# A change to a kernel

A Trainium2 kernel in raw Bass. Each change is traced through the code before it is run; then its result is given, and at the end why.

## The inputs

From the reference program:

~~~python
D_MODEL = 1024
BATCH = 1
SEQ = 256
DEPTH = 1
CHUNK = 64
SG_BLOCK = 128
A_WIDTH = 1024
A_GROUPS = 8
A_GROUP_DIM = A_WIDTH // A_GROUPS
B_WIDTH = 1024
B_GROUPS = 8
CONV_WIDTH = 3
D_FF = 4 * D_MODEL
N_BRANCHES = 2
EPS = 1e-6
IN_COLS = 2 * A_WIDTH + 3 * B_WIDTH + N_BRANCHES * D_MODEL
DEPTH_2 = 2
Q_BLOCK = 128
ROPE_THETA = 500000.0
NORM_EPS = 1e-6
N_MIXERS = 2
DA_HEADS = 8
DA_HEAD_DIM = D_MODEL // (2 * DA_HEADS)
DA_ROT = DA_HEAD_DIM // 4
MLA_HEADS = 16
MLA_Q_RANK = 384
MLA_KV_RANK = 256
MLA_NOPE = 64
MLA_ROPE = 32
MLA_V = 64
FFN_HIDDEN = 2816
N_DA_LAYERS = (DEPTH_2 + N_MIXERS - 1) // N_MIXERS
N_MLA_LAYERS = DEPTH_2 // N_MIXERS
_drawn_inputs = setup_inputs
def setup_inputs(seed=0):
    out = dict(first_inputs(seed))
    for name, value in second_inputs(seed + 1).items():
        if name != "x":
            out[name + "_2"] = value
    return out
def setup_inputs(seed=0):
    import zlib
    import numpy as np
    out = dict(_drawn_inputs(seed))
    spreads = {}
    factors = {'b_gate': 8.0,
     'attn_norm_g_2': 5.714,
     'ffn_norm_g_2': 7.228,
     'da_lam_q1_2': 8.0,
     'da_lam_k1_2': 3.233,
     'da_lam_q2_2': 2.768,
     'da_subln_g_2': 7.923,
     'mla_q_norm_g_2': 25.026,
     'mla_kv_norm_g_2': 30.852,
     'ffn_conv_b_2': 6.789,
     'final_norm_g_2': 32.211}
    for name, (base, spread) in spreads.items():
        noise = np.random.default_rng([zlib.crc32(name.encode()), seed]).standard_normal(out[name].shape)
        drawn = base * np.exp(spread * noise) if base else spread * noise
        out[name] = __import__('jax').numpy.asarray(drawn.astype(out[name].dtype))
    for name, factor in factors.items():
        out[name] = (out[name] * factor).astype(out[name].dtype)
    return out
~~~

## The kernel

This version passes the check below. Parts that the changes do not touch are left out, as marked.

~~~python
from contextlib import ExitStack
import concourse.bass as bass
from concourse import mybir
import numpy as np
ALU = mybir.AluOpType
ACT = mybir.ActivationFunctionType
AX = mybir.AxisListType
F32 = mybir.dt.float32
F32R = mybir.dt.float32r
P = 128
SEQ = 256
TT = SEQ // P
# ... lines 13 to 21 left out
DA_HEADS, DA_DIM = 8, 64
DA_ROT = DA_DIM // 4
LAMBDA_INIT = 0.2
MLA_HEADS, NOPE, ROPE, MLA_V = 16, 64, 32, 64
Q_RANK, KV_RANK = 384, 256
HEAD = NOPE + ROPE
THETA = 500000.0
RING = 4
RAW = 2
LEAD = 2
SLOT = 2048
PAIR = 2 * P
# ... lines 34 to 54 left out
N_UKV = N_MLA + 3
N_UQ = N_UKV + 2
N_WO2 = N_UQ + 8
N_FFN1 = N_WO2 + 4
N_END = N_FFN1 + 2 * FB
PLAIN = [n for n in range(N_END) if n < N_FF or N_MLA <= n < N_UKV or N_UQ <= n < N_FFN1]
def bank_of(n):
    return n % 2 if N_UQ <= n < N_WO2 else n % RING
def uses(n, bank=None):
    bank = bank_of(n) if bank is None else bank
    return sum(1 for m in PLAIN if m < n and bank_of(m) == bank)
# ... lines 66 to 71 left out
def chunk_words(n):
    n0 = gated_stage(n)
    if n0 is not None:
        return D if is_down(n - n0) else KT * PAIR
    if n == N_MLA:
        return KT * (Q_RANK + KV_RANK + ROPE - 2 * PAIR)
    if N_UQ <= n < N_WO2:
        return Q_RANK // P * PAIR
    return SLOT
def gated_stage(n):
    return next((n0 for n0 in (N_FFN0, N_FFN1) if n0 <= n < n0 + 2 * FB), None)
def raw_slot(n):
    n0 = gated_stage(n)
    return n % RAW if n0 is None else n % RAW + RAW * ((n - n0) % 4 // 2)
def loads(n):
    n0 = gated_stage(n)
    if N_UQ <= n < N_WO2:
# ... lines 89 to 128 left out
MIX, FF, QKV, FFN0, MLA, FFN1, FINAL = range(7)
# ... lines 130 to 148 left out
def build(nc, a, out):
    ctx = ExitStack()
    with ctx:
# ... lines 152 to 160 left out
        lat = sb("lat", [P, 5, 2, SEQ], F32R)
        zT = lat[:, 0:4, :, :].rearrange("p (a b) h s -> p a b h s", a=2)
# ... lines 163 to 168 left out
        ones = {w: sb(f"ones_{w}", [P, P]) for w in (D, Q_RANK, KV_RANK)}
# ... lines 170 to 187 left out
        scaled = sb("scaled", [P, SEQ])
# ... lines 189 to 211 left out
        q_sb = sb("q_sb", [P, MLA_HEADS, SEQ], F32, base_two)
# ... lines 213 to 221 left out
        raw_more = q_sb[:].rearrange("p (s a) b -> p s (a b)", s=RAW)
# ... lines 223 to 226 left out
        psum = ctx.enter_context(nc.psum_tensor("psum", [P, 8, 2, SEQ], F32))
        ups, up = psum[:, 0:2], [psum[:, 0], psum[:, 1]]
        bank = [psum[:, 2], psum[:, 3], psum[:, 6], psum[:, 7]]
        py, px = psum[:, 4], psum[:, 5]
# ... lines 231 to 235 left out
        bank_free = [sem(f"bank_free{b}") for b in range(RING)]
# ... lines 237 to 286 left out
        K0 = DA_HEADS
        def rows_bank(step, t):
            return up[t] if step == 0 else bank[ROWS_BANK[step][t]]
        def da_out_bank(c):
            return (bank[1], bank[3], up[0], up[1])[c]
        def out_bank(p):
            return bank[0] if p == 7 else bank[3]
# ... lines 294 to 305 left out
        def _(sp):
# ... lines 307 to 314 left out
            def load(n, src, i=0):
                _, kts, cols = src.shape
                dst = landing(n)[:, 0:kts * cols].rearrange("p (t c) -> p t c", c=cols)
# ... lines 318 to 320 left out
            def slot_free(n, i=0):
                if not isinstance(i, int):
                    sp.wait_ge(lo_ready, i * RING + (n - (RAW if gated_stage(n) is None else 2 * RAW) + 1))
                elif raw_before(n) is not None:
# ... lines 325 to 350 left out
            for name, rows in VEC_ROWS[1:]:
# ... lines 352 to 354 left out
                elif len(v.shape) == 2:
# ... lines 356 to 358 left out
                sp.dma_start(vec_rows[COL[name]:COL[name] + rows, 0, :], src).then_inc(vec_landed, 16)
# ... lines 360 to 424 left out
            for l, n0 in ((0, N_FFN0), (1, N_FFN1)):
                if l == 1:
# ... lines 427 to 431 left out
                    for c in range(8):
                        load_uq(N_UQ + c, w_uq[:, :, c * 2 * HEAD:(c + 1) * 2 * HEAD])
                    load_square(N_WO2, w_o2)
# ... lines 435 to 447 left out
        def _(pe):
            mm = nc.tensor.matmul
            def weight(n, part, cols, kt, c0, m):
                return whl[:, n % RING, part, kt * cols + c0:kt * cols + c0 + m]
# ... lines 452 to 463 left out
            def take(n, i=0):
                pe.wait_ge(lo_ready, i * RING + (n + 1))
                if not (isinstance(i, int) and uses(n) + i == 0):
                    pe.wait_ge(bank_free[bank_of(n)], i + uses(n))
                return bank[bank_of(n)]
            def project(n, src, i=0, cols=PAIR, blocks=((0, P), (P, P)), kts=KT, first=None, half=None):
                b = take(n, i) if half in (None, 0) else bank[bank_of(n)]
                order = [(j, kt) for j in range(len(blocks)) for kt in range(kts) if half in (None, j)]
                if first is not None:
                    order.sort(key=lambda at: at[1])
                for j, kt in order:
                    if first is not None and j == 0:
                        first(kt)
                    c0, m = blocks[j]
                    last = columns(b[0:m, j, :], n, cols, kt, c0, m, hi_lo(src, kt),
                                   j == 0 and kt == 0, kt == kts - 1)
                if half in (None, 1):
                    last.then_inc(chunk_used, 1)
            def project_tokens(n, src, first=None, half=None):
                b = take(n) if half in (None, 0) and n >= N_MIX else bank[bank_of(n)]
# ... lines 484 to 506 left out
            def turn_reciprocal(half, bank):
                for t in range(TT):
                    last = nc.tensor.transpose(bank[:, 1, t * P:(t + 1) * P], rstd[:, half, t * P:(t + 1) * P], ident)
# ... lines 510 to 512 left out
            nc.tensor.transpose(bank[3][:, 0, 0:KT], vec_rows[0:KT, 0, :], ident[0:KT, 0:KT]).then_inc(mix_turned, 1)
# ... lines 514 to 524 left out
            turn_x(bank, vtok, 0, None)
            pe.wait_ge(xn_ready, 2)
            turn_x(bank, vtok, 1, xn_turned)
# ... lines 528 to 531 left out
            def v_rows(n):
                order = [(t, at) for t in range(TT) for at in range(KT // 2)]
                for t, at in order:
# ... lines 535 to 541 left out
                    w_hi, w_lo = [weight(n, part, 2 * PAIR, at, 0, 2 * PAIR) for part in range(2)]
                    last = tokens(flat(bank[n // 2 * 2 + t]), n, w_hi, w_lo, hi_lo(hT, kt), t, kt == 0, kt == KT - 1)
# ... lines 544 to 548 left out
            def turn_vectors():
# ... lines 550 to 552 left out
                for v, rows in enumerate(VEC_TILES):
                    last = nc.tensor.transpose(pyf[:, VEC_AT[v]:VEC_AT[v] + rows], vec_rows[0:rows, v, :],
                                               ident[0:rows, 0:rows])
# ... lines 556 to 563 left out
            def mixer(i, spatial=False):
                for s in range(4):
# ... lines 566 to 571 left out
                    project(N_MIX + s, hT, i)
# ... lines 573 to 585 left out
            with pe.Fori(0, 4) as i:
                project(N_GATE, hT, i)
                pe.wait_ge(a_ready, 4)
                project(N_GATE + 1, aT, i)
                project(N_GATE + 2, hT, i)
                pe.wait_ge(c_ready, 4)
                project(N_GATE + 3, cT, i)
# ... lines 593 to 595 left out
            def project_square(n0, src, first):
                for c in range(4):
                    project(n0 + c, src, first=first if c == 0 else None)
            def ffn(l, n0, units, kts, k):
# ... lines 600 to 619 left out
                def token_sum(t, half):
                    return bank[2 * t + half].rearrange("p a b -> p (a b)")
                def down_tokens(j, m, q, i=0):
# ... lines 623 to 627 left out
                    for t in range(TT):
                        for half in range(2):
                            w_hi, w_lo = [weight(n, part, D, 0, half * D // 2, D // 2) for part in range(2)]
# ... lines 631 to 634 left out
                def down_unit(j, m, q, i=0):
# ... lines 636 to 642 left out
                    for blk in range(KT):
                        for kt in range(kts):
                            z = zT[:, q, kt + late_z(l, j, units), :, :]
                            last = columns(bank[blk // 2][:, blk % 2, :], n, D, kt, blk * P, P,
                                           (z[:, 0, :], z[:, 1, :]),
                                           begin and kt == 0 and blk % 2 == 0, end and kt == kts - 1)
# ... lines 649 to 678 left out
            def mean_rows():
                pe.wait_ge(ss_ready, sum(SUMS[:QKV]) + 1)
# ... lines 681 to 684 left out
            def rows(step, h, ts=range(TT), ats=range(KT // 2), by_tile=False):
                n = N_DA + 2 * step + h
                order = [(t, at) for t in ts for at in ats]
                if by_tile:
                    order.sort(key=lambda o: o[1])
                for t, at in order:
                    kt = h * (KT // 2) + at
                    if t == 0 and at == 0:
                        pe.wait_ge(lo_ready, n + 1)
                    if kt == 0 and step >= 2:
                        pe.wait_ge(rows_read, 2 * step + t - 2)
                    if step == 0 and t == 0:
                        pe.wait_ge(h_ready, KT * QKV + kt + 1)
                    if step == 0 and t == 1 and kt == 0:
                        pe.wait_ge(ffs[0]["up_read"], FF_UNITS)
                    w_hi, w_lo = [weight(n, part, 2 * PAIR, at, 0, 2 * PAIR) for part in range(2)]
                    last = tokens(flat(rows_bank(step, t)), n, w_hi, w_lo, hi_lo(hT, kt), t, kt == 0, kt == KT - 1)
                    if t == 0 and kt == KT - 1:
                        last.then_inc(rows_first, 1)
                    if t == TT - 1 and at == KT // 2 - 1:
                        last.then_inc(chunk_used, 1)
            def turn_rows(x, t):
# ... lines 707 to 709 left out
                for i in range(4):
                    last = nc.tensor.transpose(flat(bank[3])[:, i * P:(i + 1) * P], qk_rows[x % 2][:, t, i * P:(i + 1) * P],
# ... lines 712 to 732 left out
            def da_scores(h):
# ... lines 734 to 736 left out
                part = [slice(c * DA_DIM, (c + 1) * DA_DIM) for c in range(2)]
                scores(up, [q_sb[r, h, :] for r in part], [k_sb[r, K0 + h, :] for r in part])
            def da_turn(h):
                if h == 0:
                    pe.wait_ge(std_ready, sum(SUMS[:QKV + 1]))
# ... lines 742 to 756 left out
            def wo(c, kts):
                n = N_WO + 2 * (kts[0] // 4) + c // 2
                pe.wait_ge(lo_ready, n + 1)
                if kts[0] == 0:
                    pe.wait_ge(*((rows_read, 11), (rows_read, 12), (om_ready, 2), (om_ready, 2))[c])
                for kt in kts:
                    pe.wait_ge(om_ready, kt // 2 + 1)
                    for blk in range(2):
                        last = columns(bank[WO_BANK[c]][:, blk, :], n, 2 * PAIR, kt % 4, (c % 2 * 2 + blk) * P, P,
                                       hi_lo(mT, kt), kt == 0 and blk == 0, kt == KT - 1)
                if kts[-1] % 4 == 3 and c % 2 == 1:
                    last.then_inc(chunk_used, 1)
                elif kts[-1] == KT - 1:
                    last.then_inc(wo_done, 1)
            early, late = range(0, 2), range(2, 4)
            rows(0, 0, by_tile=True)
            rows(0, 1, (0,))
            mean_rows()
            rows(0, 1, (1,))
            rows(1, 0, (0,))
# ... lines 777 to 787 stand in the diff
            rows(2, 1, (0,))
            da_scores(0)
            rows(2, 1, (1,))
            rows(3, 0, (0,))
            da_scores(1)
            da_turn(0)
            rows(3, 0, (1,))
            da_weigh(0)
            rows(3, 1, (0,))
            da_scores(2)
            da_turn(1)
            rows(3, 1, (1,))
            da_weigh(1)
            rows(4, 0, (0,))
            turn_rows(2, 0)
            da_scores(3)
            da_turn(2)
            rows(4, 0, (1,))
            turn_rows(2, 1)
            da_weigh(2)
            rows(4, 1, (0,))
            da_turn(3)
            rows(4, 1, (1,))
            da_weigh(3)
            rows(5, 0, (0,))
            turn_rows(3, 0)
            rows(5, 0, (1,))
            turn_rows(3, 1)
            da_outputs(0)
            rows(5, 1, (0,), early)
            da_scores(4)
            da_outputs(1)
            rows(5, 1, (0,), late)
            rows(5, 1, (1,), early)
            da_scores(5)
            rows(5, 1, (1,), late)
# ... lines 824 to 849 left out
            project(N_MLA, hT, cols=160, blocks=((0, P), (64, HEAD)), first=h_tile(MLA))
            mean(MLA)
            project(N_MLA + 1, hT)
            project(N_MLA + 2, hT)
# ... lines 854 to 859 left out
            pe.wait_ge(bank_free[N_MLA % RING], uses(N_MLA) + 1)
# ... lines 861 to 863 left out
            for c in range(2):
                n = N_UKV + c
                pe.wait_ge(lo_ready, n + 1)
                for b in range(RING):
                    if c == 0:
                        pe.wait_ge(bank_free[b], uses(N_UKV, b))
                    else:
                        pe.wait_ge(k_read, b + 1)
                    for j in range(2):
                        for kt in range(2):
                            last = columns(bank[b][0:HEAD, j, :], n, D, kt, (2 * b + j) * P, HEAD,
                                           hi_lo(lat, 3 + kt), j == 0 and kt == 0, kt == 1)
# ... lines 876 to 880 left out
                for t in range(TT):
# ... lines 882 to 885 left out
                    for kt in range(2):
                        w_hi, w_lo = [whl[:, n % RING, part, kt * D:(kt + 1) * D].rearrange(
                            "p (h s e) -> p h s e", s=2, e=MLA_V)[:, :, 1, :] for part in range(2)]
                        last = tokens(up[t][:], n, w_hi, w_lo, hi_lo(lat, 3 + kt), t, kt == 0, kt == 1)
# ... lines 890 to 893 left out
                if c == 0:
                    pe.wait_ge(r_read, 1)
                    latent_mean(0, Q_RANK, (sq[1][:, 0, :], sq[2][:, 0, :], sq[2][:, 1, :]), 3)
            def mla_scores(p):
                n = N_UQ + p
                pe.wait_ge(bank_free[bank_of(n)], uses(n) + 1)
                if p == 0:
                    pe.wait_ge(v_read, 4)
                    pe.wait_ge(kpe_spread, 1)
                else:
                    pe.wait_ge(prob_ready, DA_HEADS + p)
                pair = range(2 * p, 2 * p + 2)
                scores(up, [q_sb[:, h, :] for h in pair], [k_sb[:, h, :] for h in pair])
            def mla_turn(p):
                pe.wait_ge(prob_ready, DA_HEADS + p + 1)
                turn(prob[:, p % 2], DA_HEADS + p)
            def mla_weigh(p):
                if p > 0:
                    pe.wait_ge(ov_read, p)
                pe.wait_ge(turn_read, DA_HEADS + p + 1)
# ... lines 914 to 917 left out
                pe.wait_ge(ov_read, p + 1)
                if 0 < p < 7:
                    pe.wait_ge(om_ready, 4 + p)
                for t in range(TT):
                    last = nc.tensor.transpose(out_bank(p)[:, p % 2, t * P:(t + 1) * P], otok[:, t, p * P:(p + 1) * P], ident)
                last.then_inc(o_turned, 1)
            def part(n, kts):
                b = take(n) if 0 in kts else bank[bank_of(n)]
                for kt in kts:
                    om_block(kt)
                    for blk in range(2):
                        last = columns(b[:, blk, :], n, PAIR, kt, blk * P, P, hi_lo(mT, kt),
                                       kt == 0 and blk == 0, kt == KT - 1)
                if KT - 1 in kts:
# ... lines 932 to 950 stand in the diff
            part(N_WO2, range(4, 6))
            mla_weigh(7)
            mla_outputs(6)
            mla_outputs(7)
            part(N_WO2 + 1, range(0, 6))
            part(N_WO2, range(6, 8))
            part(N_WO2 + 1, range(6, 8))
            project(N_WO2 + 2, mT)
            project(N_WO2 + 3, mT)
            ffn(2, N_FFN1, FB, 1, FFN1)
        @block.scalar
        def _(act):
            step = Steps(act, act_step)
            fn = nc.scalar.activation
            def split_hi(n, i=0):
                if isinstance(i, int):
                    n, i = n + i * RING, 0
                if n >= N_END:
                    return
                slot, w = n % RING, chunk_words(n)
                act.wait_ge(landed[raw_slot(n)], i * landed_per_pass(n) + landed_count(n))
                if not (isinstance(i, int) and n + i * RING < RING):
                    act.wait_ge(chunk_used, i * RING + (n - RING + 1))
                fn(whl[:, slot, 0, 0:w], landing(n)[:, 0:w], ACT.Copy).then_inc(hi_ready, 1)
# ... lines 975 to 980 left out
            def deviation(k, half=0):
                if k != FINAL and half == 0:
                    fn(eps[:, 1:2], eps[:, 0:1], ACT.Sqrt)
                act.wait_ge(mean_ready, sum(SUMS[:k]) + half + 1)
                both = k == QKV and half == 0
                fn(std[:, half, :], px[:, half, :], ACT.Sqrt,
                   bias=eps[:, 2:3] if both else eps[:, 0:1]).then_inc(std_ready, 1)
# ... lines 988 to 991 left out
            def round_h(kt):
                act.wait_ge(xn_turned, kt // 2 + 1)
                fn(hT[:, kt, 0, :], bank[kt // 2][:, kt % 2, :], ACT.Identity, scale=mix_g[:, kt:kt + 1]).then_inc(h_hi, 1)
# ... lines 995 to 1023 left out
            def take_v(g, t):
# ... lines 1025 to 1028 left out
                fn(vtok[:, t, 2 * g * PAIR:2 * (g + 1) * PAIR], bank[2 * g + t][:].rearrange("p a b -> p (a b)"),
                   ACT.Gelu).then_inc(bank_free[2 * g + t], 1)
            for c in range(4):
                n = N_V + c
                if n + LEAD < N_MIX:
                    split_hi_half(n + LEAD, 0)
                    split_hi_half(n + LEAD, 1)
                else:
                    split_hi(n + LEAD)
# ... lines 1038 to 1041 left out
            for t in range(TT):
                take_v(1, t)
                act.wait_ge(bank_free[t], 1)
                act.wait_ge(bank_free[2 + t], 1)
# ... lines 1046 to 1050 left out
            def mixer(i):
                n = N_MIX
                split_hi(n + LEAD, i)
                free_wait(n, i)
                if not (isinstance(i, int) and i == 0):
                    act.wait_ge(bank_free[2], i + uses(n + 2))
                fn(t_act[:, 1, :, :], bank[0][:], ACT.Copy).then_inc(bank_free[0], 1)
                split_hi(n + 1 + LEAD, i)
                split_hi(n + 2 + LEAD, i)
                act.wait_ge(bank_free[2], i + (uses(n + 2) + 1))
                fn(cT[:, bass.ds(i * 2, 2), 0, :], t_dve[:, 1, :, :], ACT.Copy).then_inc(c_hi, 1)
                split_hi(n + 3 + LEAD, i)
# ... lines 1063 to 1065 left out
                fn(t_act[:, 0, :, :], bank[3][:], ACT.Gelu).then_inc(bank_free[3], 1)
# ... lines 1067 to 1070 left out
            fn(final_g[:, KT:2 * KT], final_g[:, 0:KT], ACT.Sqrt)
            act.wait_ge(lam_sum, 1)
            fn(lam[:, 2:4], lam[:, 0:2], ACT.Exp).then_inc(lam_exp, 1)
            with act.Fori(1, 4) as i:
                mixer(i)
            with act.Fori(0, 4) as i:
                for s in range(4):
                    n = N_GATE + s
                    split_hi(n + LEAD, i)
                    if s % 2 == 0:
                        free_wait(n, i)
                        for b in range(2):
                            ins = fn(t_act[:, s // 2, b, :], bank[s][:, b, :], ACT.Sigmoid,
                                     bias=vcol[:, bass.ds(i * 2 + (COL["b_gate"] + KT * (s // 2) + b), 1)])
                        ins.then_inc(bank_free[s], 1)
# ... lines 1086 to 1101 stand in the diff
                conv = lambda tap, b, j: vcol[:, bass.ds(j + (conv_col(l - 1, tap) + FB * b), 1)]
                def unit(j, m, i=0, ahead=None):
                    q = j % 2 if isinstance(j, int) else (m // 2 + 1) % 2
                    if ahead is None:
                        ahead = (m + 3, m + 4) if l == 0 else (m + 4, m + 5)
                    def split(k):
                        if k < len(ahead):
                            split_hi(n0 + ahead[k], i)
                    if l == 0:
                        split(0)
                        split(1)
                    else:
                        last = isinstance(j, int) and j == units - 1
                        act.wait_ge(f["up_read"], j + 1)
                        for b in range(2):
# ... lines 1117 to 1124 stand in the diff
                    late = late_z(l, j, units)
                    if m > 1 and not late:
                        act.wait_ge(chunk_used, i * RING + (n0 + m + 2))
                    if l == 0:
# ... lines 1129 to 1136 stand in the diff
                deviation(k)
                if l > 0:
                    split_hi(n0 + 3)
                    fn(eps[:, 3:4], eps[:, 0:1], ACT.Silu)
                unit(0, 0, ahead=(3,) if l == 0 else (4,))
                unit(1, 1, ahead=(4,) if l == 0 else (5,))
                unit(2, 2)
                passes = units // 2 - 2
                whole = passes if l == 0 else passes - 2
                with act.Fori(0, whole) as i:
                    unit(i * 2 + 3, 4, i)
                    unit(i * 2 + 4, 6, i)
                for i in range(whole, passes):
                    unit(i * 2 + 3, 4, i)
                    unit(i * 2 + 4, 6, i)
                if l == 0:
                    unit(units - 1, 2 * units - 4)
                    split_hi(n0 + 2 * units + 1)
# ... lines 1155 to 1158 left out
                else:
                    for c in range(4):
                        act.wait_ge(f["x_done"], c + 1)
                        round_x(c, gain)
                        if k + 1 != QKV:
# ... lines 1164 to 1169 left out
            def exponentials(h, g, banks):
                act.wait_ge(neg_max, g + 1)
                if h >= 2:
                    if g < DA_HEADS:
# ... lines 1174 to 1210 left out
            def deviation_rows():
                fn(eps[:, 1:2], eps[:, 0:1], ACT.Sqrt)
                act.wait_ge(mean_ready, sum(SUMS[:QKV]) + 1)
# ... lines 1214 to 1229 left out
                fn(to, rows_bank(step, t)[:].rearrange("p a b -> p (a b)"), ACT.Copy, scale=scale).then_inc(rows_read, 1)
            def take_columns(x, t):
                act.wait_ge(rows_turned, 2 * x + t + 1)
                at = 4 * (x // 2)
                to = q_sb[:, at:at + 4, :] if x % 2 == 0 else k_sb[:, K0 + at:K0 + at + 4, :]
                fn(to[:, :, t * P:(t + 1) * P], bank[3][:].rearrange("p a (b c) -> p (a b) c", c=P),
                   ACT.Copy).then_inc(turned_read, 1)
            n = N_DA + LEAD
            split_hi(n)
            deviation_rows()
            split_hi(n + 1)
            take_rows(0, 0)
            take_rows(0, 1)
            split_hi(n + 2)
            take_columns(0, 0)
# ... lines 1245 to 1253 stand in the diff
            fn(eps[:, 3:4], eps[:, 0:1], ACT.Exp)
            take_rows(2, 0)
            exponentials(0, 0, up)
            take_rows(2, 1)
            split_hi(n + 6)
            take_turned(0)
            exponentials(1, 1, up)
            split_hi(n + 7)
            take_turned(1)
            take_rows(3, 0)
            exponentials(2, 2, up)
            take_rows(3, 1)
            split_hi(n + 8)
            output_squares(0)
            take_columns(2, 0)
# ... lines 1269 to 1271 left out
            split_hi(n + 9)
# ... lines 1273 to 1276 left out
            split_hi(n + 10)
# ... lines 1278 to 1280 left out
            split_hi(n + 11)
# ... lines 1282 to 1287 left out
            split_hi(n + 12)
# ... lines 1289 to 1291 left out
            split_hi(n + 13)
            take_turned(5)
            exponentials(6, 6, up)
            split_hi(n + 14)
# ... lines 1296 to 1301 left out
            split_hi(n + 15)
# ... lines 1303 to 1310 left out
            def latent(s):
                act.wait_ge(bank_free[(N_MLA + s) % RING], uses(N_MLA + s) + 1)
                for k in LATENTS[s]:
                    fn(lat[:, k, 0, :], hf[:, k, :], ACT.Identity, scale=latent_gain(k)).then_inc(lat_hi, 1)
# ... lines 1315 to 1322 left out
            split_hi(N_MLA + LEAD)
            deviation(MLA)
            latent(0)
            split_hi(N_MLA + 1 + LEAD)
            latent(1)
            split_hi(N_MLA + 2 + LEAD)
            latent_deviation(1, 0)
            latent(2)
            for c in range(2):
                split_hi(N_UKV + c + LEAD)
                if c == 1:
                    latent_deviation(0, 1)
                if c == 0:
                    take_reciprocal(1)
                for t in range(TT):
                    if t == 0:
                        act.wait_ge(kv_done, 5 * c + 5)
                    else:
                        free_wait(N_UKV + c)
# ... lines 1342 to 1347 stand in the diff
            for c in range(9):
                proj, sc, tn, _, ot = [lag <= c < 8 + lag for lag in range(5)]
                if ot:
                    pair_turned_out(c - 4)
                if sc:
# ... lines 1353 to 1359 stand in the diff
            pair_turned_out(6)
            pair_turned_out(7)
            square_stage(N_WO2, column("ffn_norm_g_2", KT), LEAD + 1)
            ffn(2, N_FFN1, FB, FFN1)
            y_flat = t_act[:].rearrange("p a b c -> p (a b c)")
            for t in range(TT):
                if t == 0:
                    act.wait_ge(y_sum, 1)
                else:
                    act.wait_ge(chunk_used, N_END)
                    act.wait_ge(y_sq, t)
                fn(y_flat, psum[:, 2 + 4 * t:4 + 4 * t].rearrange("p c a b -> p (c a b)"), ACT.Square,
                   accum_out=ystat[:, 0, t:t + 1]).then_inc(y_sq, 1)
                act.wait_ge(y_sq, t + 1)
                fn(ystat[:, 1, t:t + 1], ystat[:, 0, t:t + 1], ACT.Sqrt, bias=eps[:, 0:1], scale=1.0 / D).then_inc(y_std, 1)
        @block.gpsimd
        def _(pool):
            pool.wait_ge(kpe_ready, 1)
            rows = slice(NOPE, P)
            for h in range(MLA_HEADS):
                ins = nc.gpsimd.tensor_copy(k_sb[rows, h, :], hf[rows, 6, :])
            ins.then_inc(kpe_spread, 1)
        @block.vector
        def _(dve):
# ... lines 1384 to 1386 left out
            def split_lo(n, i=0):
                if isinstance(i, int):
                    n, i = n + i * RING, 0
                if n >= N_END:
                    return
                slot, w = n % RING, chunk_words(n)
                dve.wait_ge(hi_ready, i * RING + (n + 1))
                tt(whl[:, slot, 1, 0:w], landing(n)[:, 0:w], whl[:, slot, 0, 0:w].bitcast(F32),
                   ALU.subtract).then_inc(lo_ready, 1)
            def chunk_wait(n, i=0):
                dve.wait_ge(chunk_used, i * RING + (n + 1))
# ... lines 1398 to 1414 left out
            def sum_x_gain():
# ... lines 1416 to 1419 left out
                dve.wait_ge(sq_ready, sum(SQUARES[:QKV]) + 1)
# ... lines 1421 to 1428 left out
            def over_blocks(row):
                return row.unsqueeze(1).broadcast_to([row.shape[0], 2, SEQ])
# ... lines 1431 to 1438 left out
            def rest_h(kt):
                dve.wait_ge(h_hi, kt // 2 * 2 + 2)
                stt(hT[:, kt, 1, :], bank[kt // 2][:, kt % 2, :], mix_g[:, kt:kt + 1], hT[:, kt, 0, :].bitcast(F32),
# ... lines 1442 to 1449 left out
            for w in (D, Q_RANK, KV_RANK):
# ... lines 1451 to 1454 left out
            copy(mix_g[:], bank[3][:, 0, 0:KT]).then_inc(mix_g_read, 1)
# ... lines 1456 to 1495 left out
            for c in range(4):
                n = N_V + c + LEAD
# ... lines 1498 to 1500 left out
                else:
                    split_lo(n)
# ... lines 1503 to 1507 left out
            def mix_scale():
                dve.wait_ge(bsb_landed, 16)
                for g in range(A_GROUPS):
                    if g % 2 == 0:
                        dve.wait_ge(mix_done, g // 2 + 1)
                    rows = bsb[:, g:g + 1, :].broadcast_to([P, TT, P])
                    stt(mixed[:, g, :].rearrange("p (t i) -> p t i", t=TT),
                        mix_bank[g // 2][:, g % 2, :].rearrange("p (t i) -> p t i", t=TT),
                        gain("norm_v_g", g), rows, ALU.mult, ALU.add).then_inc(mix_read, 1)
# ... lines 1517 to 1525 left out
            def mixer(i, spatial=False):
                n = N_MIX
                split_lo(n + LEAD, i)
                split_lo(n + 1 + LEAD, i)
                if spatial:
                    take_vectors()
                chunk_wait(n + 1, i)
                dve.wait_ge(bank_free[0], i + (uses(n) + 1))
                own = i + (uses(n + 1) + 1)
                tt(conv_in[:, 0, :, 2:], bank[1][:], t_act[:, 1, :, :], ALU.mult).then_inc(bank_free[1], 1)
                dve.wait_ge(bank_free[1], own)
# ... lines 1537 to 1541 left out
                split_lo(n + 2 + LEAD, i)
                chunk_wait(n + 2, i)
                tt(t_dve[:, 1, :, :], conv_out[:, 0, :, :], bank[2][:], ALU.mult).then_inc(bank_free[2], 1)
# ... lines 1545 to 1547 left out
                split_lo(n + 3 + LEAD, i)
                dve.wait_ge(c_hi, i + 1)
                dve.wait_ge(bank_free[2], i + (uses(n + 2) + 1))
                tt(cT[:, bass.ds(i * 2, 2), 1, :], t_dve[:, 1, :, :], cT[:, bass.ds(i * 2, 2), 0, :].bitcast(F32),
                   ALU.subtract).then_inc(c_ready, 1)
                dve.wait_ge(bank_free[3], i + (uses(n + 3) + 1))
# ... lines 1554 to 1564 left out
            dve.wait_ge(lam_exp, 1)
            step.wait(step.mark(tt(lam[:, 4:5], lam[:, 3:4], lam[:, 2:3], ALU.subtract)))
            ts(lam[:, 5:6], lam[:, 4:5], -LAMBDA_INIT, None, ALU.add)
            with dve.Fori(0, 4) as i:
                n = N_GATE
                for s in range(4):
                    split_lo(n + s + LEAD, i)
                    if s % 2 == 1:
                        chunk_wait(n + s, i)
                        dve.wait_ge(bank_free[s - 1], i + (uses(n + s - 1) + 1))
                        tt(conv_out[:, s // 2, :, :], bank[s][:], t_act[:, s // 2, :, :],
                           ALU.mult).then_inc(bank_free[s], 1)
                        dve.wait_ge(bank_free[s], i + (uses(n + s) + 1))
                tt(t_dve[:, 0, :, :], conv_out[:, 0, :, :], conv_out[:, 1, :, :], ALU.add).then_inc(m_f, 1)
                dve.wait_ge(m_hi, i + 1)
# ... lines 1580 to 1585 stand in the diff
                    tt(xT[:, 2 * c:2 * c + 2, :], xT[:, 2 * c:2 * c + 2, :], bank[n % RING][:],
                       ALU.add).then_inc(bank_free[n % RING], 1)
                    if c < 3 and lead == LEAD:
                        split_lo(n + lead)
# ... lines 1590 to 1596 stand in the diff
            def ffn(l, n0, units, k, gain=None):
                f = ffs[l]
                def unit(j, m, i=0, ahead=None):
                    q = j % 2 if isinstance(j, int) else (m // 2 + 1) % 2
                    ahead = (m + 3, m + 4) if ahead is None else ahead
                    late = late_z(l, j, units)
                    def split(k):
                        if k < len(ahead):
                            split_lo(n0 + ahead[k], i)
                    chunk_wait(n0 + m, i)
                    scale = over_blocks(rstd[:, 0, :])
                    if l == 0:
                        tt(t_act[:, q, :, :], up[q][:], scale, ALU.mult).then_inc(f["up_read"], 1)
                        dve.wait_ge(f["up_read"], j + 1)
                        stt(t_dve[:, q, :, :], t_act[:, q, :, :], 0.0, t_act[:, q, :, :], ALU.max,
                            ALU.mult).then_inc(f["z_f"], 1)
                        split(0)
                        split(1)
                        z_lo, z_f, z_hi = zT[:, q, :, 1, :], t_dve[:, q, :, :], zT[:, q, :, 0, :]
                    else:
# ... lines 1617 to 1621 left out
                        split(0)
# ... lines 1623 to 1631 left out
                        split(1)
# ... lines 1633 to 1635 left out
                if k != FFN1:
                    split_lo(n0 + 2)
# ... lines 1638 to 1651 left out
                if l == 0:
                    unit(units - 1, 2 * units - 4)
                    split_lo(n0 + 2 * units + 1)
                else:
                    unit(units - 1, 2 * units - 5, ahead=(2 * units - 1,))
                    split_lo(n0 + 2 * units)
                    split_lo(n0 + 2 * units + 1)
                if gain is None:
                    return
                for c in range(4):
                    if c < 3:
                        dve.wait_ge(f["sum_done"], c + 1)
                    else:
                        chunk_wait(n0 + 2 * units - 1)
                    tt(xT[:, 2 * c:2 * c + 2, :], xT[:, 2 * c:2 * c + 2, :], bank[c][:], ALU.add).then_inc(f["x_done"], 1)
                    if c > 0:
                        rest_x(k + 1, c - 1, gain)
                    if k + 1 != QKV and c > 1:
                        add_pair(k + 1, c - 1)
                rest_x(k + 1, 3, gain)
                if k + 1 == QKV:
# ... lines 1673 to 1678 left out
            def take_deviation():
                dve.wait_ge(std_ready, sum(SUMS[:QKV]) + 1)
# ... lines 1681 to 1700 left out
            def pair_max(p):
                q = p % 4
                dve.wait_ge(score_done, p + 1)
                step.wait(step.mark(nc.vector.memset(ups[0:CHUNK, :, :, CHUNK:P], MASKED)))
                flat = ups.rearrange("p c a b -> p c (a b)")
                largest = stat[:, q, 0:4].rearrange("p (c t) -> p t c", t=TT)
                for t, cols in enumerate((slice(0, P), slice(P, 3 * P))):
                    ins = nc.vector.tensor_reduce(largest[:, t, :], flat[:, :, cols], AX.X, ALU.max, negate=True)
                ins.then_inc(neg_max, 1)
            def weights(h):
# ... lines 1711 to 1713 left out
                scaled = step.mark(ts(stat[:, q, 12:14], stat[:, q, 10:12], lam[:, 5:6], None, ALU.mult))
# ... lines 1715 to 1732 left out
                step.wait(step.mark(nc.vector.reciprocal(ostat[:, 2, k], ostat[:, 1, k])))
                factor = ostat[:, 2, k].rearrange("p (t b) -> p t b", t=TT).unsqueeze(3).broadcast_to([P, TT, 2, P])
                tt(opair[:, :, c], opair[:, :, c], factor, ALU.mult).then_inc(of_ready, 1)
            def split_outputs(c):
                dve.wait_ge(o_hi, c + 1)
                stt(mT[:, 2 * c:2 * c + 2, 1, :], da_out_bank(c)[:], subln[:, 0:1],
                    mT[:, 2 * c:2 * c + 2, 0, :].bitcast(F32), ALU.mult, ALU.subtract).then_inc(om_ready, 1)
            n = N_DA + LEAD
            split_lo(n)
            take_deviation()
            split_lo(n + 1)
            rope(0, 0)
            rope(0, 1)
            split_lo(n + 2)
            sum_x(QKV, 1)
# ... lines 1748 to 1755 stand in the diff
            weights(0)
            pair_max(1)
            split_lo(n + 6)
            weights(1)
            pair_max(2)
            split_lo(n + 7)
            rope(2, 0)
            weights(2)
            take_outputs(0)
            rope(2, 1)
            pair_max(3)
            split_lo(n + 8)
            weights(3)
            rope(3, 0)
            split_lo(n + 9)
            rope(3, 1)
            take_outputs(1)
            split_lo(n + 10)
            norm_outputs(0)
            norm_outputs(1)
            split_lo(n + 11)
            pair_max(4)
# ... lines 1778 to 1780 left out
            pair_max(5)
            split_lo(n + 12)
            weights(5)
            pair_max(6)
            split_lo(n + 13)
            weights(6)
            pair_max(7)
# ... lines 1788 to 1792 left out
            split_lo(n + 14)
            norm_outputs(3)
            split_outputs(3)
            split_lo(n + 15)
            for c in range(4):
                if c % 2 == 0:
                    dve.wait_ge(wo_done, c // 2 + 1)
                else:
                    chunk_wait(N_WO + 2 + c // 2)
                tt(xT[:, 2 * c:2 * c + 2, :], xT[:, 2 * c:2 * c + 2, :], bank[WO_BANK[c]][:], ALU.add).then_inc(wo_read, 1)
# ... lines 1803 to 1809 left out
            def latent_out(s):
                n = N_MLA + s
                chunk_wait(n)
                b = bank[n % RING]
# ... lines 1814 to 1816 left out
                else:
                    at = min(LATENTS[s])
                    ins = tt(hf[:, at:at + 2, :], b[:], over_blocks(rstd[:, 0, :]), ALU.mult)
                ins.then_inc(bank_free[n % RING], 1)
            def latent_rest(s):
                for k in LATENTS[s]:
                    at = sum(LATENTS, ()).index(k)
                    dve.wait_ge(lat_hi, at + 1)
                    stt(lat[:, k, 1, :], hf[:, k, :], latent_gain(k), lat[:, k, 0, :].bitcast(F32), ALU.mult,
                        ALU.subtract).then_inc(lat_ready, 1)
            split_lo(N_MLA + LEAD)
# ... lines 1828 to 1830 left out
            split_lo(N_MLA + 1 + LEAD)
            latent_out(1)
            latent_rest(1)
            split_lo(N_MLA + 2 + LEAD)
            dve.wait_ge(bank_free[N_MLA % RING], uses(N_MLA) + 1)
            rows = slice(NOPE, P)
            latent_out(2)
            dve.wait_ge(lat_std, 1)
            nc.vector.reciprocal(rstd[:, 1, :], std[:, 1, :]).then_inc(r_ready, 1)
            latent_rest(2)
            dve.wait_ge(kpe_rot, 1)
            step.mark(tt(hf[rows, 6, :], py[rows, 0, :], cos_mla[rows], ALU.mult))
            step.wait(step.mark(tt(hf[rows, 7, :], py[rows, 1, :], sin_mla[rows], ALU.mult)))
            tt(hf[rows, 6, :], hf[rows, 6, :], hf[rows, 7, :], ALU.add).then_inc(kpe_ready, 1)
            dve.wait_ge(r_ready, 2)
            for c in range(2):
                split_lo(N_UKV + c + LEAD)
                for b in range(RING):
                    dve.wait_ge(kv_done, 5 * c + b + 1)
                    h = 8 * c + 2 * b
                    tt(k_sb[0:NOPE, h:h + 2, :], bank[b][0:NOPE], over_blocks(rstd[0:NOPE, 1, :]),
                       ALU.mult).then_inc(k_read, 1)
                    if c == 1 and b == 0:
# ... lines 1854 to 1860 stand in the diff
                step.wait(step.mark(nc.vector.reciprocal(stat[:, q, 8:12], stat[:, q, 4:8])))
                factor = stat[:, q, 8:12].rearrange("p (c t) -> p t c", t=TT).unsqueeze(3).broadcast_to([P, TT, 2, MLA_V])
                dve.wait_ge(pv_done, DA_HEADS + p + 1)
                tt(otok[:, :, p * P:(p + 1) * P].rearrange("p t (c e) -> p t c e", c=2),
                   py[:, 0, :].rearrange("p (c t e) -> p t c e", c=2, t=TT), factor, ALU.mult).then_inc(ov_read, 1)
# ... lines 1866 to 1889 stand in the diff
            square_stage(N_WO2, FFN1, column("ffn_norm_g_2", KT), LEAD + 1)
            ffn(2, N_FFN1, FB, FFN1)
            dve.wait_ge(final_landed, 16)
            for t in range(TT):
                dve.wait_ge(y_std, t + 1)
                step.wait(step.mark(nc.vector.reciprocal(ystat[:, 2, t:t + 1], ystat[:, 1, t:t + 1])))
                for half in range(2):
                    cols = slice(half * D // 2, (half + 1) * D // 2)
                    stt(v_sb[:, t, cols], bank[2 * t + half].rearrange("p a b -> p (a b)"), ystat[:, 2, t:t + 1],
                        final_row[:, cols], ALU.mult, ALU.mult).then_inc(y_ready, 1)
def kernel(**inputs):
    import concourse.bacc as bacc
    from concourse.bass_utils import run_bass_kernel_spmd
    nc = bacc.Bacc("TRN2", target_bir_lowering=False, num_devices=1)
# ... lines 1904 to 1911 left out
~~~

## The check

Each version is built for the chip and then run in the instruction-level simulator with its race detector on. The run must end, and the outputs must be finite and agree with the reference within bounds. A version can fail by a data race, a semaphore race, a deadlock, NaN or inf, wrong values, a read of memory that it has not written, or a refusal by the build. The simulator fills memory that was never written with NaN and refuses most reads of bytes that still belong to an earlier tile. The race detector takes semaphore waits and drains, with what follows from them, as order. Queue order serves between TensorE's matmuls and transposes, except in the row-tile case below; on another engine it does not order a compute instruction's write after an earlier compute instruction's read, whatever the distance. It also counts as data races, when nothing orders them, two engines on one PSUM bank and 32-partition quadrant, reads included; two matmuls from different row tiles of one tiling mode into one bank and quadrant; and two Pool instructions in which different Q7 cores both read or both write the same 16 partitions, the cores being counted from each operand's start partition. A wait on an engine's compute instruction covers its earlier compute instructions. Most reads of SBUF or PSUM bytes last written under another tensor's name are refused, padding included.

## Change 1, to the kernel above

~~~diff
--- before.py
+++ after.py
@@ -777,11 +777,10 @@
             turn_rows(0, 0)
             rows(1, 0, (1,))
             turn_rows(0, 1)
-            rows(1, 1, (0,))
+            rows(1, 1)
+            rows(2, 0, (0,))
             pe.wait_ge(std_ready, sum(SUMS[:QKV]) + 1)
             mean(QKV, 1)
-            rows(1, 1, (1,))
-            rows(2, 0, (0,))
             turn_rows(1, 0)
             rows(2, 0, (1,))
             turn_rows(1, 1)
@@ -932,19 +931,29 @@
                     last.then_inc(chunk_used, 1)
             pe.wait_ge(k_read, 8)
             pe.wait_ge(lat_ready, 5)
-            for c in range(9):
-                proj, sc, tn, wt, ot = [lag <= c < 8 + lag for lag in range(5)]
-                if proj:
-                    project(N_UQ + c, lat, kts=Q_RANK // P)
-                if sc:
-                    mla_scores(c - 1)
+            def query(p):
+                project(N_UQ + p, lat, kts=Q_RANK // P)
+            query(0)
+            query(1)
+            mla_scores(0)
+            query(2)
+            query(3)
+            for c in range(2, 9):
+                _, _, tn, wt, ot = [lag <= c < 8 + lag for lag in range(5)]
+                mla_scores(c - 1)
+                if c + 2 < 8:
+                    query(c + 2)
                 if wt:
                     mla_weigh(c - 3)
                 if ot:
                     mla_outputs(c - 4)
+                if c == 6:
+                    part(N_WO2, range(0, 1))
+                if c == 7:
+                    part(N_WO2, range(1, 3))
                 if tn:
                     mla_turn(c - 2)
-            part(N_WO2, range(0, 4))
+            part(N_WO2, range(3, 4))
             mla_weigh(6)
             mla_outputs(5)
             mla_turn(7)
@@ -1086,16 +1095,13 @@
                 act.wait_ge(m_f, i + 1)
                 fn(mT[:, bass.ds(i * 2, 2), 0, :], t_dve[:, 0, :, :], ACT.Copy).then_inc(m_hi, 1)
             def square_stage(n0, gain, lead=LEAD):
-                if lead == LEAD:
-                    split_hi(n0 + LEAD)
+                split_hi(n0 + lead)
                 for c in range(4):
                     n = n0 + c
                     act.wait_ge(bank_free[n % RING], uses(n) + 1)
                     round_x(c, gain)
                     square_x(c)
-                    if lead > LEAD:
-                        split_hi(n + lead)
-                    elif c < 3:
+                    if c < 3:
                         split_hi(n + 1 + lead)
             def ffn(l, n0, units, k, gain=None):
                 f = ffs[l]
@@ -1117,8 +1123,7 @@
                             ins = fn(conv_out[:, q, b, :], conv_in[:, q, b, 2:], ACT.Identity, bias=conv(3, b, j),
                                      scale=conv(2, b, j))
                         ins.then_inc(f["conv_b"], 1)
-                        if not last:
-                            split(0)
+                        split(0)
                         act.wait_ge(f["conv_g"], j + 1)
                         fn(t_act[:, q, 0, :], conv_out[:, q, 0, :], ACT.Silu).then_inc(f["silu"], 1)
                     act.wait_ge(f["z_f"], j + 1)
@@ -1129,8 +1134,6 @@
                         fn(zT[:, q, :, 0, :], t_dve[:, q, :, :], ACT.Copy).then_inc(f["z_hi"], 1)
                     else:
                         fn(zT[:, q, late, 0, :], t_dve[:, q, 0, :], ACT.Copy).then_inc(f["z_hi"], 1)
-                        if last:
-                            split(0)
                         split(1)
                 if k != FFN1:
                     split_hi(n0 + 2)
@@ -1245,9 +1248,9 @@
             take_columns(0, 1)
             split_hi(n + 3)
             take_rows(1, 0)
-            deviation(QKV, 1)
             take_rows(1, 1)
             split_hi(n + 4)
+            deviation(QKV, 1)
             take_columns(1, 0)
             take_columns(1, 1)
             split_hi(n + 5)
@@ -1342,6 +1345,7 @@
                     fn(v_sb[:, t, c * 512:(c + 1) * 512].rearrange("p (a b) -> p a b", a=2), up[t][:],
                        ACT.Copy, scale=r_tok[:, TT + t:TT + t + 1]).then_inc(v_read, 1)
             split_hi(N_UQ + LEAD)
+            split_hi(N_UQ + LEAD + 1)
             def pair_turned_out(p):
                 act.wait_ge(o_turned, 4 + p + 1)
                 fn(mT[:, p, 0, :], out_bank(p)[:, p % 2, :], ACT.Copy).then_inc(o_hi, 1)
@@ -1353,7 +1357,7 @@
                     exponentials(c - 1, DA_HEADS + c - 1, up)
                 if tn:
                     take_turned(DA_HEADS + c - 2, 2)
-                if c < 8:
+                if 0 < c < 8:
                     split_hi(N_UQ + c + LEAD + 1)
             pair_turned_out(5)
             take_turned(DA_HEADS + 7, 2)
@@ -1580,6 +1584,8 @@
                 tt(mT[:, bass.ds(i * 2, 2), 1, :], t_dve[:, 0, :, :], mT[:, bass.ds(i * 2, 2), 0, :].bitcast(F32),
                    ALU.subtract).then_inc(m_ready, 1)
             def square_stage(n0, k, gain, lead=LEAD):
+                if lead > LEAD:
+                    split_lo(n0 + lead)
                 for c in range(4):
                     n = n0 + c
                     chunk_wait(n)
@@ -1590,7 +1596,7 @@
                     rest_x(k, c, gain)
                     if c > 0:
                         add_pair(k, c)
-                    if c < 3 and lead > LEAD:
+                    if 0 < c < 3 and lead > LEAD:
                         split_lo(n + lead)
                 tt(ss[:, 0, :], ss[:, 0, :], ss[:, 1, :], ALU.add).then_inc(ss_ready, 1)
                 split_lo(n0 + 3 + lead)
@@ -1748,8 +1754,8 @@
             split_lo(n + 3)
             rope(1, 0)
             rope(1, 1)
+            split_lo(n + 4)
             step.wait(step.mark(reciprocal_deviation(QKV, 1)))
-            split_lo(n + 4)
             normalise_x()
             split_lo(n + 5)
             pair_max(0)
@@ -1854,7 +1860,6 @@
                         dve.wait_ge(lat_std, 2)
                         step.wait(step.mark(nc.vector.reciprocal(rstd[:, 0, :], std[:, 0, :])))
                         step.wait(step.mark(stt(scaled[:], rstd[:, 0, :], MLA_SCALE, cos_mla, ALU.mult, ALU.mult)))
-            split_lo(N_UQ + LEAD)
             def pair_outputs(p):
                 q = p % 4
                 dve.wait_ge(prob_ready, DA_HEADS + p + 1)
@@ -1866,24 +1871,31 @@
             def pair_rest(p):
                 dve.wait_ge(o_hi, 4 + p + 1)
                 tt(mT[:, p, 1, :], out_bank(p)[:, p % 2, :], mT[:, p, 0, :].bitcast(F32), ALU.subtract).then_inc(om_ready, 1)
-            for c in range(9):
-                proj, sc, _, wt, ot = [lag <= c < 8 + lag for lag in range(5)]
-                if proj:
-                    n = N_UQ + c
-                    chunk_wait(n)
-                    tt(q_sb[:, 2 * c:2 * c + 2, :], bank[bank_of(n)], over_blocks(scaled[:]),
-                       ALU.mult).then_inc(bank_free[bank_of(n)], 1)
-                if sc:
+            def take_query(p):
+                n = N_UQ + p
+                chunk_wait(n)
+                tt(q_sb[:, 2 * p:2 * p + 2, :], bank[bank_of(n)], over_blocks(scaled[:]),
+                   ALU.mult).then_inc(bank_free[bank_of(n)], 1)
+            take_query(0)
+            split_lo(N_UQ + LEAD)
+            take_query(1)
+            split_lo(N_UQ + LEAD + 1)
+            for c in range(1, 9):
+                if c > 1:
                     pair_max(DA_HEADS + c - 1)
-                    if c < 8:
-                        split_lo(N_UQ + c + LEAD)
-                if wt:
+                else:
+                    pair_max(DA_HEADS)
+                    take_query(2)
+                if c + 2 < 8:
+                    take_query(c + 2)
+                if c < 8:
+                    split_lo(N_UQ + c + LEAD + 1)
+                if c >= 3:
                     pair_outputs(c - 3)
-                if ot:
+                if c >= 4:
                     pair_rest(c - 4)
             pair_outputs(6)
             pair_rest(5)
-            split_lo(N_WO2 + LEAD)
             pair_outputs(7)
             pair_rest(6)
             pair_rest(7)
~~~

### Trace

1. Hunks in order.
 - PE QKV: `rows(1, 1)` whole and `rows(2, 0, (0,))` move ahead of `mean(QKV, 1)` (px, row banks).
 - PE MLA: `query(2)` and `query(3)` issue right after `mla_scores(0)`, then `query(c+2)`; `part(N_WO2, ...)` starts at c=6 and c=7.
 - ACT `square_stage`: first split hoisted.
 - ACT ffn (2 hunks): the last unit's `split(0)` goes before the `conv_g` wait.
 - ACT QKV: `deviation(QKV, 1)` after `take_rows(1, 1)` and `split_hi(n + 4)`.
 - ACT MLA (2 hunks): a second split is hoisted, and the loop skips c=0.
 - DVE `square_stage` (2 hunks): first `split_lo` hoisted, `0 < c < 3`.
 - DVE QKV: `split_lo(n + 4)` before the reciprocal.
 - DVE MLA (2 hunks): `take_query` runs ahead and the splits are one chunk further ahead.

2. Numbers. The constants' definitions are partly left out. From 4 V chunks, 16 mixer, 16 gate, 4 square, 32 ff, 12 DA, 4 WO and 44 FFN0, N_MLA=132, N_UKV=135, N_UQ=137, N_WO2=145, N_FFN1=149. This agrees with `split_lo(n + 15)` landing on N_FFN0+1. `bank_of` puts even queries in bank[1] and odd ones in bank[0]. N_WO2 goes to bank[1], +1 to bank[2], +2 to bank[3], +3 to bank[0].

3. QKV order on PE. `rows(1, 1)` takes t=0 then t=1; step 1 has no `rows_read` wait. `rows(2, 0, (0,))` waits `rows_read` ≥ 2, from `take_rows(0, 0)` and `(0, 1)`, and `lo_ready` ≥ N_DA+5, which `split_lo(n + 2)` supplies. None of these needs the second mean.
 ACT: `take_rows(1, 1)` needs rows already issued, and `split_hi(n + 4)` needs `chunk_used` ≥ N_DA+3. Then `deviation(QKV, 1)` waits for mean_ready, which PE reaches while waiting on ACT only for work that stands earlier in ACT's order, such as `std_ready` and `rows_read` at older counts. DVE: `split_lo(n + 4)` then matches ACT's order. The cycle does not form.

4. Could the early step-2 rows hit a bank whose DVE reader was ordered only through mean's wait? DVE's FFN additions read `bank[c]` before `rest_x`, and step 0 already waited `h_ready` for every kt. That wait is earlier on PE, so bank reads from the ffn are covered; step 0 and 1 reads are covered by `rows_read`. Moving `mean` later keeps its own `std_ready` wait directly in front, so px loses no order. The bodies of `mean` and `ROWS_BANK` are left out.

5. ffn last unit. DVE's ahead is `(2 * units - 1,)`, chunk n0+43, with m=39; ACT's own list is left out. `split_hi` for that chunk needs `chunk_used` ≥ n0+40, so chunk n0+39. That is the chunk DVE waited for before `up_read`; ACT's `split(0)`, one chunk further (n0+44), needs chunk n0+40, whose `down_unit` on PE waits for nothing of the last unit. No other split sits between the old and new place, so `hi_ready` numbers stay in order.

6. MLA start. ACT splits 139 (`chunk_used` ≥ 136) and 140 (`chunk_used` ≥ 137, chunk 136 used); PE finishes both before the queries. SP's load of 140 needs 138 split, done at UKV c=1. DVE runs take_query(0), split_lo(139), take_query(1), split_lo(140).
 PE: query(0) needs `lo_ready` ≥ 138, query(1) ≥ 139, both earlier. mla_scores(0) needs take_query(0), `v_read` and `kpe_spread`. query(2) needs 140 and bank_free[1] = uses+1, query(3) needs 141 and take_query(1). DVE's `pair_max(8)` waits only for scores(0). `scaled` was finished by `step.wait` before take_query(0).

7. Trip c=1 on DVE: pair_max(8), take_query(2), take_query(3), split_lo(141) needing `hi_ready` ≥ 142. ACT c=1 does exponentials(0) and then split_hi(141), needing `chunk_used` ≥ 138. PE c=2: scores(1) waits `prob_ready` ≥ 9, query(4) needs `lo_ready` ≥ 142 and take_query(2); both exist.

8. Trip c=4 or 5. DVE c=4 takes query(6) and splits 144; ACT's split_hi(144) follows take_turned(10), which needs PE's turn(2) in c=4, after query(6) whose chunk 143 was split at c=3. At c=5 query(7) needs 144 split, done. DVE then splits 145, with ACT needing `chunk_used` ≥ 142. Each PE need comes from an earlier DVE trip.

9. Early output projection. At c=6, `take(145)` needs `lo_ready` ≥ 146 (DVE c=5) and bank_free[1] ≥ uses(145), which ends with take_query(6) at c=4. So bank[1] is free of its DVE reader. `om_block` is left out; the required blocks exist in time: pair_rest(0) at DVE c=4, pair_rest(1) at c=5, pair_rest(2) at c=6, and the last needs PE's mla_outputs(2) at c=6 and ACT's copy, neither behind PE c=7. Hence part(1..2) at c=7 can proceed, and turn(5) follows it.

10. Does anything clear bank[1] while its sum is open over more instructions? Per the Trainium skill's PSUM page, a `first_mm` clears the has_written bits over the bank and the quadrants written, and a later matmul then overwrites. Scores go to `up`, weigh to py, outputs to bank[3] for p<7 and bank[0] for p=7. `turn`'s bank is left out, but the old order put turn(c-2) after project(c), whose bank[1] result might still be unread for even c; the open sum also spanned turn(7). Query(7), in bank[0], ends before c=6. Later kt pieces do not set the clearing flag: it is `kt == 0 and blk == 0`.

11. Is q_sb overwritten early? `raw_more` aliases q_sb, and split_lo(147) now runs at c=7, before scores(7) reads heads 14 and 15. That lets chunk 149 load, but it uses raw slot 1, as 150 uses slot 0. The q_sb slots first serve 151 (slot 3), behind 150 on SP. Chunk 150 replaces 148 in slot 0, so its slot needs `lo_ready` ≥ 149. split_lo(148) now stands at the head of `square_stage`, after pair_max(15) waited `score_done` for the last scores. The exact SP waits are partly left out; the order holds through 150.

12. square_stage at N_WO2. ACT: 148, then 149, 150, 151. DVE: 148 first, 149 at c=1, 150 at c=2, 151 at the end. split_hi(148) needs `chunk_used` ≥ 145, query(7) used. split_hi(149) needs 146, which PE reaches without the new split. No number is missing or doubled. For lead == LEAD the ACT sequence n0+2..n0+5 is unchanged, and DVE's new line is skipped.

13. Split tally in the MLA loop: ACT 139, 140, then c=1..7 gives 141..147. DVE gives the same. The removed `split_lo(N_WO2 + LEAD)` was 147, now c=7. At c=7 ACT reaches split_hi(147) after turn(5), which PE issues independently of 147.

14. Weighing. All of PE's waits in the MLA loop come from earlier trips, bank reuse is guarded, and chunk numbers are continuous. The riskiest access is the early sum in bank[1], closed by `pe.wait_ge(bank_free[bank_of(n)], i + uses(n))`; next is the q_sb landing, closed by split_lo(148) coming after pair_max(15). The forecast is a pass, with the left-out lines as the remaining risk.

Verdict before the run: it passes the check (chance of passing: 83 in 100).

### Result

The version passed the check. It also gave the right result on a Trainium2 chip.

## Why change 1 passed

A near version deadlocked:

~~~text
DeadlockException: Deadlock detected!
simulate(): machine quiescent with 13 timeline(s) still parked — deadlock:
  Core 0: PE waits for DVE, DVE waits for PE.
  The program has branches, so an instruction said to be still to come may never run.
  Core 0: PE is stuck at I-4197 (EventSemaphore, just before kernel.py:456): lo_ready (Sem105) is 141 and must be >= 142. DVE I-7650 (TensorTensor, kernel.py:1398) would add 1, but comes 1 instruction after I-7648, where DVE is stuck; 23 more instructions would add to it.
[cut]
~~~

From that version to this one:

~~~diff
--- before.py
+++ after.py
@@ -1889,6 +1889,6 @@
                 if c + 2 < 8:
                     take_query(c + 2)
-                if 1 < c < 8:
-                    split_lo(N_UQ + c + LEAD)
+                if c < 8:
+                    split_lo(N_UQ + c + LEAD + 1)
                 if c >= 3:
                     pair_outputs(c - 3)
@@ -1897,5 +1897,4 @@
             pair_outputs(6)
             pair_rest(5)
-            split_lo(N_WO2 + LEAD)
             pair_outputs(7)
             pair_rest(6)
~~~

The easiest break is the look-ahead of `query(c + 2)`. At c=2 PE issues query(4), chunk 141, and `take` waits for `lo_ready` ≥ 142. DVE's own c=2 trip runs `take_query(4)`, whose `chunk_wait(n)` needs `chunk_used` ≥ 142, and only that query supplies it. So chunk 141 must be split before `take_query(4)` on DVE. `split_lo(N_UQ + c + LEAD + 1)` under `if c < 8` does so at c=1: 137 + 1 + 2 + 1 = 141.

The near version had `if 1 < c < 8` with `split_lo(N_UQ + c + LEAD)`. It split nothing at c=1 and placed chunk 141 at c=2, behind `take_query(4)`. The message fits: `lo_ready` is 141 and must be ≥ 142, and DVE's I-7650, the next increment, lies after I-7648, where DVE is stuck. That I-7648 belongs to `take_query(4)` is likely; the message prints no semaphore for it. Moving the splits up one chunk makes the loop end at 147, so the separate `split_lo(N_WO2 + LEAD)`, also 147, has to go. The rule comes from the code's semaphore counts, and the message confirms it.

The trace in hindsight. The forecast was right. Step 7 decided it: `split_lo(141)` at DVE c=1 and query(4) at PE c=2 needing `lo_ready` ≥ 142, with step 8 for later trips and step 13 for the tally. The message's 142 confirms N_UQ = 137, which step 2 had partly inferred from left-out constants. Step 14 ranked the early bank[1] sum and the q_sb landing above this look-ahead, yet the near run broke at the look-ahead. Steps 4, 5, 9, 10 and 11 rested partly on left-out lines (the `mean` body and `ROWS_BANK`, ACT's ahead list, `om_block`, `turn`'s bank, SP's waits). The simulator pass closes those doubts for the check; on the chip only the right result is known.

To carry over. When a producer's work is issued further ahead, check that on the consumer's queue the split feeding each issue stands before the consumer's wait for that issue's result, and recount the chunk numbers at both ends of the loop.
